# A change to a kernel

A Trainium2 kernel in raw Bass. Each change is traced through the code before it is run; then its result is given, and at the end why.

## The inputs

From the reference program:

~~~python
D_MODEL = 2048
BATCH = 1
SEQ = 256
DEPTH = 1
EPS = 1e-6
Q_BLOCK = 128
NEG = -1e30
MLA_HEADS = 8
MLA_Q_RANK = 512
MLA_KV_RANK = 256
MLA_NOPE = 128
MLA_ROPE = 64
MLA_V = 128
ROPE_THETA = 10000.0
NSA_HEADS = 16
NSA_KV_GROUPS = 2
NSA_HPG = NSA_HEADS // NSA_KV_GROUPS
NSA_DK = 64
NSA_DV = 64
CMP_LEN = 32
CMP_STRIDE = 16
CMP_HIDDEN = 256
SEL_LEN = 64
SEL_TOPK = 16
WINDOW = 512
FORCE_BONUS = 1e4
NSA_KV_WIDTH = NSA_KV_GROUPS * (NSA_DK + NSA_DV)
MIX_WIDTH = MLA_HEADS * MLA_V + NSA_HEADS * NSA_DV
MLP_HIDDEN = 4 * D_MODEL
IN_SIZES = (MLA_Q_RANK, MLA_KV_RANK, MLA_ROPE, NSA_HEADS * NSA_DK,
            NSA_KV_WIDTH, NSA_KV_WIDTH, NSA_KV_WIDTH, 3 * NSA_HEADS)
IN_WIDTH = sum(IN_SIZES)
kernel_name = "hybrid_mla_nsa_block"
_drawn_inputs = setup_inputs
def setup_inputs(seed: int = 0) -> dict:
    key = jax.random.key(seed)
    ks = jax.random.split(key, 24)
    f32 = jnp.float32
    def w(k, shape, fan_in):
        return jax.random.normal(k, shape, f32) * (fan_in ** -0.5)
    def gain(k, shape):
        return 1.0 + 0.02 * jax.random.normal(k, shape, f32)
    L = DEPTH
    return {
        "x": jax.random.normal(ks[0], (BATCH, SEQ, D_MODEL), f32),
        "positions": jnp.broadcast_to(jnp.arange(SEQ, dtype=jnp.int32), (BATCH, SEQ)),
        "attn_norm_w": gain(ks[1], (L, D_MODEL)),
        "w_in": w(ks[2], (L, D_MODEL, IN_WIDTH), D_MODEL),
        "mla_q_norm_w": gain(ks[3], (L, MLA_Q_RANK)),
        "mla_w_uq": w(ks[4], (L, MLA_Q_RANK, MLA_HEADS * (MLA_NOPE + MLA_ROPE)), MLA_Q_RANK),
        "mla_kv_norm_w": gain(ks[5], (L, MLA_KV_RANK)),
        "mla_w_ukv": w(ks[6], (L, MLA_KV_RANK, MLA_HEADS * (MLA_NOPE + MLA_V)), MLA_KV_RANK),
        "cmp_pos_k": 0.1 * jax.random.normal(ks[7], (L, CMP_LEN, NSA_DK), f32),
        "cmp_pos_v": 0.1 * jax.random.normal(ks[8], (L, CMP_LEN, NSA_DV), f32),
        "cmp_w1_k": w(ks[9], (L, CMP_LEN * NSA_DK, CMP_HIDDEN), CMP_LEN * NSA_DK),
        "cmp_w2_k": w(ks[10], (L, CMP_HIDDEN, NSA_DK), CMP_HIDDEN),
        "cmp_w1_v": w(ks[11], (L, CMP_LEN * NSA_DV, CMP_HIDDEN), CMP_LEN * NSA_DV),
        "cmp_w2_v": w(ks[12], (L, CMP_HIDDEN, NSA_DV), CMP_HIDDEN),
        "mla_out_norm_w": gain(ks[13], (L, MLA_HEADS * MLA_V)),
        "nsa_out_norm_w": gain(ks[14], (L, NSA_HEADS * NSA_DV)),
        "w_o": w(ks[15], (L, MIX_WIDTH, D_MODEL), MIX_WIDTH),
        "mlp_norm_w": gain(ks[16], (L, D_MODEL)),
        "w_up": w(ks[17], (L, D_MODEL, MLP_HIDDEN), D_MODEL),
        "w_down": w(ks[18], (L, MLP_HIDDEN, D_MODEL), MLP_HIDDEN),
        "final_norm_w": gain(ks[19], (D_MODEL,)),
    }
def setup_inputs(seed=0):
    import zlib
    import numpy as np
    out = dict(_drawn_inputs(seed))
    spreads = {}
    factors = {'mla_q_norm_w': 5.986,
     'mla_kv_norm_w': 3.747,
     'cmp_pos_k': 8.0,
     'mla_out_norm_w': 5.162,
     'nsa_out_norm_w': 5.519,
     'mlp_norm_w': 3.818,
     'final_norm_w': 2.929}
    for name, (base, spread) in spreads.items():
        noise = np.random.default_rng([zlib.crc32(name.encode()), seed]).standard_normal(out[name].shape)
        drawn = base * np.exp(spread * noise) if base else spread * noise
        out[name] = __import__('jax').numpy.asarray(drawn.astype(out[name].dtype))
    for name, factor in factors.items():
        out[name] = (out[name] * factor).astype(out[name].dtype)
    return out
~~~

## The kernel

This version passes the check below. Parts that the changes do not touch are left out, as marked.

~~~python
from contextlib import ExitStack
import numpy as np
import concourse.bass as bass
from concourse import mybir
F32 = mybir.dt.float32
F32R = mybir.dt.float32r
I32 = mybir.dt.int32
ALU = mybir.AluOpType
ACT = mybir.ActivationFunctionType
AX = mybir.AxisListType
P = 128
T, D = 256, 2048
TT = T // P
KT = D // P
EPS = 1e-6
QR, KVR, NOPE, ROPE, MH, MV = 512, 256, 128, 64, 8, 128
NH, NG, DK = 16, 2, 64
CMP_LEN, CMP_STRIDE, CMP_HID = 32, 16, 256
NC = (T - CMP_LEN) // CMP_STRIDE + 1
# ... lines 20 to 22 left out
CW = 832
BW = 816
OFF_Q = CW
OFF_B = CW + NH * DK
MLA_SCALE = float(NOPE + ROPE) ** -0.5
NSA_SCALE = float(DK) ** -0.5
HALF = ROPE // 2
SLOPE = [float(np.float32(2.0 ** (-8.0 / NH)) ** (h + 1)) for h in range(NH)]
BIG = 1e30
SEEN = 3 * P
# ... lines 33 to 38 left out
PRM = dict(attn=0, mlp=16, c=32, y=38, posk=54, posv=70)
NPRM = 86
C_IN, B_IN, UQ_PE, UQ_NOPE, UKV_K, UKV_V, WO_M, WO_N, MLP0 = 0, 8, 16, 17, 19, 20, 33, 41, 49
CMP = (21, 23, 25, 27)
A_IN = (22, 24, 26, 28, 29, 30, 31, 32)
RAW, SPLIT = 4, 2
# ... lines 45 to 48 left out
def split_slot(c):
    return (c + 1) % SPLIT
STEPS = [("mla", h, h, 0) for h in range(MH)]
for _u in range(MH, 16):
    _a = 2 * (_u - MH)
    STEPS += [("slc", _u, _a, 0), ("win", _u, _a, 1), ("slc", _u, _a + 1, 0), ("win", _u, _a + 1, 1), ("cmp", _u, _a, 2)]
NMLA = MH
LAG = 3
LASTSTEP = {s[1]: i for i, s in enumerate(STEPS)}
SOFT = {i: n for n, i in enumerate([i for i, s in enumerate(STEPS) if s[0] != "cmp"])}
# ... lines 59 to 81 stand in the diff
    for _n in range(4):
        PLAN += [("q", (_c, _n))] + {0: [("hi", (_c + 1, 0))], 1: [("lo", (_c + 1, 0)), ("hi", (_c + 1, 1))],
                                     2: [("lo", (_c + 1, 1))]}.get(_n, []) + _step(_s)
        _s += 1
assert _s > len(STEPS) + LAG + 1
HALVED = [i[0] for kind, i in PLAN if kind == "hi" and i[1] == 0]
FREED = list(range(CMP[0], A_IN[3]))
TURNS = ((0, 1, 2, 3), (4, 5, 6, 7))
def build(nc, a, out):
    with ExitStack() as ctx:
        def seq(base, *specs):
            made = []
            for name, shape, dt in specs:
                made.append(nc.alloc_sbuf_tensor_at(name, shape, dt, offset=base))
                base += (4 * int(np.prod(shape[1:])) + 31) // 32 * 32
            return (*made, base)
        X_AT = (nc.sbuf_base + 31) // 32 * 32
        xT, Y_AT = seq(X_AT, ("xT", [P, 2, KT, T], F32R))
        yT, W_AT = seq(Y_AT, ("yT", [P, 16, 2, T], F32R))
        w_hi, w_lo, raw, F_AT = seq(W_AT, ("w_hi", [P, SPLIT, 2048], F32R), ("w_lo", [P, SPLIT, 2048], F32R),
                                    ("raw", [P, RAW, 2048], F32))
        YN_AT = Y_AT + 4 * 8 * 2 * T
        cT, _ = seq(YN_AT, ("cT", [P, 2, 6, T], F32R))
# ... lines 105 to 108 left out
        kcT, e = seq(KC_AT, ("kcT", [P, 4, T], F32))
        assert e <= W_AT
        h1a, h1b, e = seq(KC_AT, ("h1a", [2 * NC, 2, CMP_HID], F32), ("h1b", [2 * NC, 2, CMP_HID], F32))
        assert e <= W_AT
        sink, kd, e = seq(Y_AT, ("sink", [P, D], F32), ("kd", [P, 8, TT, 2, DK], F32))
# ... lines 114 to 123 stand in the diff
            ("ssq", [P, 16], F32), ("root_w", [P, 4], F32))
        (posf, posi, den, scl, nmax, cden, cmx, cgate, valid, invf, gates, dist, mask, cdist, cdi, kv_sb, k2h, probT,
         sq, sqacc, w2k, w2v, kc2, vcmp, prm, M_AT) = seq(
            A_AT, ("posf", [P, TT], F32), ("posi", [P, TT], I32), ("den", [P, 40, 2], F32), ("scl", [P, 40, 2], F32),
            ("nmax", [P, 40, 2], F32), ("cden", [P, NH * TT], F32), ("cmx", [P, NH * TT], F32),
            ("cgate", [P, NH // 2, TT, 2], F32), ("valid", [P, TT], F32), ("invf", [P, HALF], F32),
            ("gates", [P, TT, 3 * NH], F32), ("dist", [P, SEEN], F32), ("mask", [P, SEEN], F32),
            ("cdist", [P, TT, NC], F32), ("cdi", [P, TT, NC], I32), ("kv_sb", [P, TT, BW], F32), ("k2h", [P, 4, T], F32R),
            ("probT", [P, 2, 512], F32), ("sq", [P, 2, T], F32),
            ("sqacc", [P, 2, T], F32), ("w2k", [P, 2, 2, DK], F32), ("w2v", [P, 2, DK], F32),
# ... lines 134 to 143 stand in the diff
        rtmp, blkf, e = seq(R_AT, ("rtmp", [P, 2, MH * HALF], F32), ("blkf", [P, 2, 16, 2 * NC], F32))
# ... lines 145 to 150 stand in the diff
        assert e <= R_AT
        sink2, e = seq(C_END, ("sink2", [P, D], F32))
        assert e <= Q_AT
        acc, hid, e = seq(A_AT, ("acc", [P, TT, D], F32), ("hid", [P, 8, T], F32))
        assert e <= M_AT, (e, M_AT)
        fw, hidZ, e = seq(X_AT, ("fw", [P, D], F32), ("hidZ", [P, 2, 8, T], F32R))
        assert e <= Y_AT
        ps = ctx.enter_context(nc.psum_tensor("ps", [P, 8, 512], F32))
        flat = ps[:, :, :].rearrange("p b n -> p (b n)")
        def bank(b, n=512, p0=0, p1=P):
            return ps[p0:p1, b, 0:n]
        def pairs(ap):
            return ap.rearrange("p (k t) -> p k t", k=2)
        def sems(*names):
            return [ctx.enter_context(nc.semaphore(n)) for n in names]
        x_in = sems("x_in0", "x_in1", "x_in2", "x_in3")
        x_first, = sems("x_first")
        raw_in = sems(*[f"raw_in{n}" for n in range(RAW)])
        prm0_in, prm_in, cst_in, w2_in, h_in, fw_in, stored = sems("prm0_in", "prm_in", "cst_in", "w2_in", "h_in", "fw_in", "stored")
        hi_done, half_hi, lo_done, w_used, w_half = sems("hi_done", "half_hi", "lo_done", "w_used", "w_half")
        first_done, head_in, head_hi, head_lo = sems("first_done", "head_in", "head_hi", "head_lo")
        act_free, dve_free = sems("act_free", "dve_free")
        pool_c, dve_c = sems("pool_c", "dve_c")
        consts, warm, tables, prm_t, wcols_ok = sems("consts", "warm", "tables", "prm_t", "wcols_ok")
        xt_t, xt_hi, xt_lo, ct_t, ct_hi, ct_lo = sems("xt_t", "xt_hi", "xt_lo", "ct_t", "ct_hi", "ct_lo")
        ssq_ok, rs_ok, ang_ok, sin_ok = sems("ssq_ok", "rs_ok", "ang_ok", "sin_ok")
        c_norm, kpe_ok, qpe_out, qpr_ok, qn_out, kn_out, v_out = sems(
# ... lines 178 to 185 stand in the diff
        bias_ok, score_t, score_m, exp_ok, prob_ok, pt_t, pt_out, o_t = sems(
            "bias_ok", "score_t", "score_m", "exp_ok", "prob_ok", "pt_t", "pt_out", "o_t")
        y_out, y_sq, y_hi, y_lo, sq_sum, ysum_t, ysum_ok, yr_ok, guessed = sems(
            "y_out", "y_sq", "y_hi", "y_lo", "sq_sum", "ysum_t", "ysum_ok", "yr_ok", "guessed")
        up_half, up_ok, up_high, hid_ok, acc0, merged, added, weighted, normed0, normed1, fsq, root_ok = sems(
            "up_half", "up_ok", "up_high", "hid_ok", "acc0", "merged", "added", "weighted", "normed0", "normed1", "fsq", "root_ok")
        ht_t, ht_hi, ht_lo, hd_hi, hd_lo = sems("ht_t", "ht_hi", "ht_lo", "hd_hi", "hd_lo")
        last_t, last_in, last_w, root0, root1 = sems("last_t", "last_in", "last_w", "root0", "root1")
        win = a["w_in"][0].rearrange("(k p) n -> p k n", p=P)
# ... lines 195 to 200 left out
        def chunk(c):
# ... lines 202 to 210 left out
                return [uq[:, k, h:h + 4, 0:NOPE] for k in range(4)], (4, 512)
            if c <= UKV_V:
                o = 0 if c == UKV_K else NOPE
                return [ukv[:, k, :, o:o + NOPE] for k in range(2)], (2, 1024)
            if c in CMP:
# ... lines 216 to 223 stand in the diff
                return [wo[:, k:k + 2, 1024 * n:1024 * n + 1024]], (2, 1024)
            m, j = (c - MLP0) // 4, (c - MLP0) % 4
            return [up[:, 4 * j:4 * j + 4, 0, m, :]], (4, 512)
        def columns(c, half):
            n = int(np.prod(chunk(c)[1]))
# ... lines 229 to 243 left out
        def _(sp):
# ... lines 245 to 249 left out
            for c in range(LOOP0):
                if c >= RAW:
                    sp.wait_ge(lo_done, c - RAW + 1)
# ... lines 253 to 265 left out
                if c == RAW - 1:
                    for src, row, n in TABLE:
                        sp.dma_start(prm[row - KT:row - KT + n, :], src).then_inc(prm_in, 16)
                    sp.dma_start(posi[:, :], a["positions"].rearrange("b (t p) -> p (b t)", p=P),
                                  allow_slow_non_contiguous=True).then_inc(cst_in, 16)
                    sp.dma_start(invf[:, :], a["inv_freq"].rearrange("(o d) -> o d", o=1).broadcast_to((P, HALF))).then_inc(cst_in, 16)
# ... lines 272 to 278 left out
            with sp.Fori(1, G) as g:
                for j in range(GC):
                    sp.wait_ge(lo_done, LOOP0 - GC + j - RAW + 1 + GC * g)
                    half, k = j // 8, j % 4
# ... lines 283 to 307 left out
        def _(pool):
# ... lines 309 to 338 left out
            pool.tensor_scalar(r1q[:, :], r1[:, :], -NSA_SCALE, None, ALU.mult).then_inc(rs_ok, 1)
            pool.wait_ge(guessed, 2)
            improve(rc[:, :], ssq[:, 2:6], root_w[:, :])
            pool.tensor_copy(root_w[:, :], rc[:, :]).then_inc(rs_ok, 1)
# ... lines 343 to 355 left out
            for t in range(TT):
                link(rotate(c_sb[:, t, QR + KVR:CW], kpe[:, t, 0:ROPE], 1, t))
                pool.tensor_copy(kpe[:, t, ROPE:2 * ROPE], kpe[:, t, 0:ROPE]).then_inc(kpe_ok, 1)
            pool.wait_ge(act_free, 4)
            for i, off in enumerate((0, 128, 64, 192, 256, 384, 512, 640)):
                src = kv_sb[:, :, off:off + DK].unsqueeze(2).broadcast_to((P, TT, 2, DK))
                pool.tensor_copy(kd[:, i, :, :, :], src).then_inc(kd_ok, 1)
            for t in range(TT):
# ... lines 364 to 369 stand in the diff
                pool.wait_ge(y_sq, u + 1)
                if u % MH == 0:
                    pool.tensor_copy(s, sq[:, u % 2, :]).then_inc(sq_sum, 1)
                else:
                    pool.wait_ge(sq_sum, u)
                    pool.tensor_tensor(s, s, sq[:, u % 2, :], ALU.add).then_inc(sq_sum, 1)
            def root_of_sums(part, dst):
# ... lines 377 to 393 stand in the diff
                for u in range(16):
                    if LASTSTEP[u] + LAG + 1 == i:
                        sum_squares(u)
                if i == LASTSTEP[MH] + LAG + 2:
# ... lines 398 to 403 left out
                pool.wait_ge(fsq, t + 1)
                pool.tensor_tensor(h_sb[:, t, 0:1024], h_sb[:, t, 0:1024], fw[:, 0:1024], ALU.mult).then_inc(weighted, 1)
            third = h_sb[:, 0, 1024:1536]
            pool.wait_ge(fsq, 3)
# ... lines 408 to 413 stand in the diff
            else:
                eng.wait_ge(w_used, last + 1)
        @block.scalar
        def _(act):
# ... lines 418 to 420 left out
            act.activation(sink[:, 0:1], ones[:, :], ACT.Copy).then_inc(warm, 1)
            act.wait_ge(warm, 1)
            def split_hi(c, half=None):
                act.wait_ge(raw_in[raw_slot(c)], 16 * loads(c))
                if half == 0 and c - SPLIT in FREED:
                    act.wait_ge(w_half, c - SPLIT - FREED[0] + 1)
                elif c >= SPLIT:
                    act.wait_ge(w_used, c - SPLIT + 1)
                w0, w1 = columns(c, half)
                act.activation(w_hi[:, split_slot(c), w0:w1], raw[:, raw_slot(c), w0:w1], ACT.Copy)\
                    .then_inc(half_hi if half == 0 else hi_done, 1)
            def split_hi_loop(j, g):
                act.wait_ge(raw_in[j % RAW], 16 * (LOADS0[j % RAW] + j // RAW + 1 - GC // RAW) + 16 * (GC // RAW) * g)
                act.wait_ge(w_used, LOOP0 + j - GC - SPLIT + 1 + GC * g)
                act.activation(w_hi[:, j % SPLIT, :], raw[:, j % RAW, :], ACT.Copy).then_inc(hi_done, 1)
            def x_hi(k):
                act.wait_ge(xt_t, k + 1)
                act.activation(xT[:, 0, k, :], bank(4 + k % 4, T), ACT.Copy, scale=wcols[:, k:k + 1]).then_inc(xt_hi, 1)
            def c_hi(k):
                act.wait_ge(ct_t, k + 1)
                act.activation(cT[:, 0, k, :], bank(k % 4, T), ACT.Copy,
                               scale=wcols[:, PRM["c"] + k:PRM["c"] + k + 1]).then_inc(ct_hi, 1)
# ... lines 443 to 491 left out
            for t in range(TT):
                sums_ready(act, t, 1, UQ_PE - 1)
                act.activation(kv_sb[:, t, :], flat[:, 2048 + 1024 * t:2048 + 1024 * t + BW], ACT.Copy,
                               scale=r1[:, t:t + 1]).then_inc(act_free, 1)
# ... lines 496 to 503 left out
            for i, b0 in ((0, 2), (1, 4)):
                act.wait_ge(w_used, UQ_NOPE + i + 1)
                for j in range(2):
                    act.activation(qnT[:, 4 * i + 2 * j:4 * i + 2 * j + 2, :], pairs(bank(b0 + j)), ACT.Copy,
                                   scale=-MLA_SCALE).then_inc(qn_out, 1)
                split_hi(20 + i)
            act.wait_ge(blk_f, 1)
            act.wait_ge(w_used, UKV_V + 1)
            act.activation(blk[:, 0, :, :, :].rearrange("p y k n -> p (y k n)"),
                           blkf[:, :, :, :].rearrange("p y k n -> p (y k n)"), ACT.Copy).then_inc(blk_hi, 1)
            def slot(i):
                j = i - LAG
                if 0 <= j < len(STEPS):
# ... lines 517 to 520 left out
                    act.activation(probT[0:r, j % 2, 0:w], bank(6, w, 0, r), ACT.Copy).then_inc(pt_out, 1)
                j = i - LAG - 1
                if j >= 0 and LASTSTEP[STEPS[j][1]] == j:
# ... lines 524 to 530 left out
                    act.activation(ysb[:, u % 2, :], bank(7, T), ACT.Copy).then_inc(y_out, 1)
                    act.wait_ge(y_out, u + 1)
                    act.activation(yT[:, u, 0, :], ysb[:, u % 2, :], ACT.Copy,
                                   scale=wcols[:, PRM["y"] + u:PRM["y"] + u + 1]).then_inc(y_hi, 1)
                    act.activation(sq[:, u % 2, :], ysb[:, u % 2, :], ACT.Square).then_inc(y_sq, 1)
                if i in SOFT:
                    n = SOFT[i]
                    act.wait_ge(score_m, n + 1)
# ... lines 539 to 542 left out
            for kind, i in PLAN:
# ... lines 544 to 547 left out
                elif i == "keys":
                    for j in range(2):
                        act.wait_ge(kv_t, j + 3)
                        act.activation(k2h[:, 2 * j:2 * j + 2, :], pairs(bank(j)), ACT.Copy).then_inc(k_hi, 1)
                elif i == "rotary":
                    for j in range(2):
                        act.wait_ge(qp_t, j + 1)
                        act.activation(qpT[:, 2 * j:2 * j + 2, :], pairs(bank(2 + j)), ACT.Copy).then_inc(qp_out, 1)
                elif i == "rotary_k":
                    act.wait_ge(qp_t, 3)
                    act.activation(kpT[:, :], bank(6, T), ACT.Copy).then_inc(qp_out, 1)
                elif i == "gelu":
                    act.wait_ge(w_used, CMP[3] + 1)
# ... lines 561 to 575 stand in the diff
                                   pc[:, :, :, :, :].rearrange("p i t e n -> p (i t e n)"), ACT.Exp, scale=-1.0).then_inc(cs_exp, 1)
            def turned_hi(k):
                act.wait_ge(ht_t, k + 1)
                act.activation(xT[:, 0, k, :], bank(4 + k % 4, T), ACT.Copy,
                               scale=wcols[:, PRM["mlp"] + k:PRM["mlp"] + k + 1]).then_inc(ht_hi, 1)
# ... lines 581 to 585 left out
            def move_up(half, b, last, before):
                act.wait_ge(w_used, last + 1)
                if before is not None:
                    act.wait_ge(hd_lo, before)
                act.activation(hid[:, 4 * half:4 * half + 4, :], ps[:, b:b + 4, 0:T], ACT.Copy).then_inc(up_half, 1)
            def hidden_hi(pair, n, before):
                act.wait_ge(hid_ok, n)
                act.wait_ge(w_used, before)
                act.activation(hidT[:, 0, 2 * pair:2 * pair + 2, :], hid[:, 2 * pair:2 * pair + 2, :], ACT.Copy).then_inc(hd_hi, 1)
# ... lines 595 to 619 left out
            def last_hidden_hi(pair):
                act.wait_ge(hid_ok, 2 * G - 1 + pair // 2)
                act.wait_ge(w_used, LOOP0 - GC + 12 + GC * (G - 1))
                act.activation(hidZ[:, 0, 2 * pair:2 * pair + 2, :], hid[:, 2 * pair:2 * pair + 2, :], ACT.Copy).then_inc(hd_hi, 1)
# ... lines 624 to 654 left out
        def _(dve):
# ... lines 656 to 660 left out
            def low(dst, src, high, scale=None):
                if scale is None:
                    return dve.tensor_tensor(dst, src, high.bitcast(F32), ALU.subtract)
                return dve.scalar_tensor_tensor(out=dst, in0=src, scalar=scale, in1=high.bitcast(F32), op0=ALU.mult, op1=ALU.subtract)
# ... lines 665 to 731 left out
            for c in range(10, 18):
                split_lo(c)
                if c == 11:
                    dve.wait_ge(rs_ok, 2)
# ... lines 736 to 745 left out
            dve.wait_ge(gexp, 1)
# ... lines 747 to 754 left out
            m.then_inc(gate_ok, 1)
            dve.wait_ge(gate_ok, 1)
# ... lines 757 to 773 left out
            dve.wait_ge(w_used, UKV_K + 1)
            for j in range(4):
                dve.tensor_copy(knT[:, 2 * j:2 * j + 2, :], pairs(bank(j))).then_inc(kn_out, 1)
            dve.wait_ge(w_used, UKV_V + 1)
            dve.tensor_copy(v_sb[:, 0, :], flat[:, 2048:3072]).then_inc(v_out, 1)
# ... lines 779 to 781 left out
            dve.tensor_copy(v_sb[:, 1, :], flat[:, 3072:4096]).then_inc(v_out, 1)
            STEP_OF = {n: i for i, n in SOFT.items()}
            def slot(i):
                if i in SOFT:
                    n = SOFT[i]
                    kind, u, h, branch = STEPS[i]
                    dve.wait_ge(score_t, n + 1)
                    if n > LAG:
                        dve.wait_ge(pt_t, STEP_OF[n - LAG - 1] + 1)
                    if kind == "mla":
# ... lines 792 to 798 stand in the diff
                    m.then_inc(score_m, 1)
                if i == LASTSTEP[MH] + LAG + 2:
                    mean_square(0, rm[:, :])
                if i - 1 in SOFT:
                    n = SOFT[i - 1]
                    kind, u, h, branch = STEPS[i - 1]
# ... lines 805 to 811 left out
                    dve.tensor_scalar(p[:, P:SEEN], p[:, P:SEEN], scl[:, n, 1:2], None, ALU.mult).then_inc(prob_ok, 1)
                j = i - LAG - 1
                if j >= 0 and LASTSTEP[STEPS[j][1]] == j:
                    u = STEPS[j][1]
                    dve.wait_ge(y_hi, u + 1)
                    low(yT[:, u, 1, :], ysb[:, u % 2, :], yT[:, u, 0, :], wcols[:, PRM["y"] + u:PRM["y"] + u + 1]).then_inc(y_lo, 1)
            def mean_square(part, dst):
                dve.wait_ge(ysum_t, part + 1)
                square = ssq[:, 6 + 2 * part:8 + 2 * part]
                dve.tensor_scalar(square, ps[:, 7, 256:258], 1.0 / (MH * MV), EPS, ALU.mult, ALU.add).then_inc(ysum_ok, 1)
                dve.wait_ge(ysum_ok, part + 1)
                guess(dst, square).then_inc(guessed, 1)
            def add_attention(part, n, group, last):
# ... lines 825 to 827 left out
                for t in range(TT):
                    sums_ready(dve, t, group, last)
                    if part:
                        dve.wait_ge(dve_free, 2 * n + t + 1)
# ... lines 832 to 837 stand in the diff
                if kind == "lo":
                    split_lo(*i)
                elif kind == "s":
                    slot(i)
                elif i == "keys":
                    for j in range(2):
                        dve.wait_ge(k_hi, j + 1)
                        low(k2l[:, 2 * j:2 * j + 2, :], pairs(bank(j)), k2h[:, 2 * j:2 * j + 2, :]).then_inc(kv_out, 1)
# ... lines 846 to 853 left out
                elif i == "turn":
                    dve.wait_ge(g_t, 1)
                    dve.tensor_scalar(h1T[:, :, :].rearrange("p k n -> p (k n)"), bank(6, 4 * 2 * NC), 0.5, None, ALU.mult).then_inc(g_turned, 1)
                elif i == "project":
                    dve.wait_ge(k_t, 1)
                    both = ps[:, 7, 0:2 * NC].rearrange("p (g n) -> p g n", g=NG)
# ... lines 860 to 875 stand in the diff
                    part = flat[:, 1024:2048].rearrange("p (r two n) -> p r two n", two=2, n=NC + 1)
                    link(dve.tensor_tensor(rows, part[:, :, 1, 0:NC], cbias[:, :, :, :, :].rearrange("p i t e n -> p (i t e) n"), ALU.add))
                    dve.tensor_tensor(rows, part[:, :, 0, 0:NC], rows, ALU.add).then_inc(cs_in, 1)
                    dve.wait_ge(cs_in, 1)
                    link(dve.tensor_reduce(cmx[:, :], rows, AX.X, ALU.min))
                    dve.tensor_tensor(rows, rows, cmx[:, :].unsqueeze(2).broadcast_to((P, NH * TT, NC)), ALU.subtract).then_inc(cs_sub, 1)
                elif i == "weigh":
# ... lines 883 to 886 left out
                    dve.tensor_tensor(rows, rows, cden[:, :].unsqueeze(2).broadcast_to((P, NH * TT, NC)), ALU.mult).then_inc(pc_ok, 1)
# ... lines 888 to 892 left out
            def turned_lo(k):
                dve.wait_ge(ht_hi, k + 1)
                low(xT[:, 1, k, :], bank(4 + k % 4, T), xT[:, 0, k, :], wcols[:, PRM["mlp"] + k:PRM["mlp"] + k + 1]).then_inc(ht_lo, 1)
# ... lines 896 to 907 left out
            def add_down(n, group, last, before):
                for t in range(TT):
# ... lines 910 to 913 left out
                    dve.tensor_tensor(o, flat[:, c0:c0 + 1024], o, ALU.add).then_inc(dve_free, 1)
# ... lines 915 to 979 left out
            def last_add(t, c0, c1):
                o = h_sb[:, t, c0:c1]
                b0 = 2048 + 1024 * t - 1024
# ... lines 983 to 1022 left out
        def _(pe):
# ... lines 1024 to 1047 left out
            LOW, HIGH = (0, 1024), (2048, 3072)
            def stream(c, tiles, k0, base, start, stop, free=None, only=None):
                pe.wait_ge(lo_done, c + 1)
                products(split_slot(c), chunk(c)[1], lambda part, b, t: tiles(part, k0 + b, t), base, start, stop, free, only, c in FREED)
            def of_x(part, k, t):
# ... lines 1053 to 1128 left out
            def heads(c, banks, nheads, k0, nk):
# ... lines 1130 to 1139 left out
                m.then_inc(w_used, 1)
            pe.wait_ge(ct_lo, 6)
            pe.wait_ge(lo_done, UQ_PE + 1)
# ... lines 1143 to 1150 left out
            m.then_inc(w_used, 1)
# ... lines 1152 to 1154 left out
            def turn_kd(j, b):
                pe.wait_ge(kd_ok, 2 * j + 2)
# ... lines 1157 to 1168 left out
            pe.wait_ge(lo_done, UKV_V + 1)
# ... lines 1170 to 1178 left out
            m.then_inc(w_used, 1)
            def sum_over_features(part):
                pe.wait_ge(sq_sum, MH * (part + 1))
                pe.wait_ge(y_out, MH * (part + 1))
                for t in range(TT):
                    m = pe.matmul(ps[:, 7, 256 + t:257 + t], sqacc[:, part, P * t:P * t + P], ones[:, :], start=True, stop=True)
                m.then_inc(ysum_t, 1)
            SPANS = ((0, 0, P), (P, P, SEEN))
            def score(i):
                if i in SOFT:
                    n = SOFT[i]
# ... lines 1190 to 1197 stand in the diff
                        if kind == "mla":
# ... lines 1199 to 1211 stand in the diff
                        pe.wait_ge(pt_out, j)
                    kind, u, h, branch = STEPS[j]
                    if kind == "cmp":
                        pe.wait_ge(pc_ok, 1)
                        for e in range(2):
# ... lines 1217 to 1226 left out
                if 0 <= j < len(STEPS):
                    kind, u, h, branch = STEPS[j]
# ... lines 1229 to 1240 left out
                    else:
# ... lines 1242 to 1244 left out
                        else:
                            e = h % 2
                            o, first, last = ps[64 * e:64 * e + 64, 7, 0:T], branch == 0, False
                            off = 256 * (1 + branch) + 128 * (h // 8) + DK
                            v = [kv_sb[:, t, off:off + DK] for t in range(TT)]
# ... lines 1250 to 1257 stand in the diff
                    j = A_IN.index(c)
# ... lines 1259 to 1265 stand in the diff
                        pe.wait_ge(v_out, 1)
                    pe.wait_ge(lo_done, i + 1)
                    y, half, s = CMP.index(i) // 2, CMP.index(i) % 2, split_slot(i)
                    o = ps[0:2 * NC, 4 + y, 0:CMP_HID]
                    for b in range(8):
# ... lines 1271 to 1275 left out
                        if b == 3:
                            m.then_inc(w_half, 1)
                    m.then_inc(w_used, 1)
                elif kind == "q":
                    c, quarter = i
                    n, j, part = (c - WO_M) // 4, (c - WO_M) % 4, (c - WO_M) // 8
                    def free(t, n=n):
                        if n:
# ... lines 1284 to 1289 stand in the diff
                elif kind == "s":
                    slot(i)
                elif i == "keys":
                    for j in range(2):
# ... lines 1294 to 1318 left out
                elif i == "project":
                    pe.wait_ge(g_turned, 1)
                    pe.wait_ge(w2_in, 48)
                    for k in range(2):
                        pe.matmul(ps[:, 7, 0:2 * NC], w2k[:, k, :, :].rearrange("p c d -> p (c d)"), h1T[:, k, :],
                                  start=k == 0, stop=k == 1)
                    for g in range(NG):
                        for k in range(2):
# ... lines 1327 to 1348 stand in the diff
                    sum_over_features(1)
            def turn_h(k):
                if k >= 4:
                    pe.wait_ge(ht_lo, k - 3)
# ... lines 1353 to 1355 left out
            for c in range(WO_N + 4, MLP0):
                n, j = (c - WO_N) // 4, (c - WO_N) % 4
                stream(c, of_y, 8 + 2 * j, LOW, j == 0, j == 3, lambda t: pe.wait_ge(dve_free, 2 + 2 * n + t + 1))
# ... lines 1359 to 1364 left out
            def stream_loop(j, g, tiles, k0, base, start, stop, free=None):
                pe.wait_ge(lo_done, LOOP0 - GC + j + 1 + GC * g)
                products(j % SPLIT, (2, 1024), lambda part, b, t: tiles(part, k0 + b, t), base, start, stop, free)
            def of_hidden(part, k, t):
                return hidT[:, part, k, P * t:P * t + P]
            def up_products(slot, k0, b0, start, stop, free=None):
# ... lines 1371 to 1381 stand in the diff
                    pe.wait_ge(ht_lo, 4 * j + 4)
                pe.wait_ge(lo_done, MLP0 + j + 1)
                up_products(split_slot(MLP0 + j), 4 * (j % 4), 4 * (j // 4), j % 4 == 0, j % 4 == 3,
                            lambda f: pe.wait_ge(dve_free, 7 + f // 2))
# ... lines 1386 to 1388 left out
            with pe.Fori(1, G) as g:
                for j in range(GC):
# ... lines 1391 to 1394 left out
                    if j // 4 % 2 == 0:
                        pe.wait_ge(lo_done, LOOP0 - GC + j + 1 + GC * g)
# ... lines 1397 to 1413 left out
            def last_block(t, j, n0):
                high, low = (w_hi[:, j % SPLIT, :], w_lo[:, j % SPLIT, :]) if j == 6 else (w_end[:, 0, :], w_end[:, 1, :])
# ... lines 1416 to 1423 left out
            for j in (6, 7):
                pe.wait_ge(lo_done, LOOP0 - GC + j + 1 + GC * G)
                for n0 in (0, 512):
                    m = last_block(0, j, n0)
            m.then_inc(first_done, 1)
# ... lines 1429 to 1449 left out
~~~

## The check

Each version is built for the chip and then run in the instruction-level simulator with its race detector on. The run must end, and the outputs must be finite and agree with the reference within bounds. A version can fail by a data race, a semaphore race, a deadlock, NaN or inf, wrong values, a read of memory that it has not written, or a refusal by the build. The simulator fills memory that was never written with NaN and refuses most reads of bytes that still belong to an earlier tile.

## Change 1, to the kernel above

~~~diff
--- before.py
+++ after.py
@@ -59,23 +59,23 @@
 PLAN = [("k", "keys"), ("k", "rotary")]
 for _c in range(CMP[0], A_IN[3] + 1):
     PLAN += [("w", _c)] + [(part, (_c + 1, half)) for half in range(2) for part in ("hi", "lo")]
-    PLAN += {CMP[1]: [("k", "rotary_k")], CMP[3]: [("k", "gelu")], A_IN[3]: [("k", "turn")]}.get(_c, [])
+    PLAN += {CMP[1]: [("k", "rotary_k"), ("k", "rows")], CMP[2]: [("c", 0)], CMP[3]: [("k", "gelu")], A_IN[3]: [("k", "turn")]}.get(_c, [])
 _s = 0
 for _c in A_IN[4:]:
     PLAN += [("q", (_c, 0)), ("q", (_c, 1)), ("hi", (_c + 1, None))]
-    PLAN += [("k", "project")] if _s == 0 else []
-    PLAN += [("s", _s), ("q", (_c, 2)), ("q", (_c, 3)), ("lo", (_c + 1, None))]
-    PLAN += [("k", "queries")] if _c == WO_M - 1 else []
-    PLAN += [("s", _s + 1)]
+    PLAN += [("k", "project"), ("c", 1)] if _s == 0 else []
+    PLAN += [("s", _s), ("q", (_c, 2)), ("q", (_c, 3)), ("lo", (_c + 1, None)), ("s", _s + 1)]
     _s += 2
 assert _s == NMLA
-PLAN += [("k", "turn_q"), ("s", NMLA), ("k", "scores"), ("s", NMLA + 1), ("k", "soft")]
-_s = NMLA + 2
+PLAN += [("k", "out"), ("s", NMLA), ("q", (WO_M, 0)), ("hi", (WO_M + 1, 0)), ("c", 2), ("s", NMLA + 1), ("q", (WO_M, 2)),
+         ("lo", (WO_M + 1, 0)), ("c", 3), ("hi", (WO_M + 1, 1)), ("k", "scores"), ("s", NMLA + 2), ("k", "soft"), ("q", (WO_M, 1)),
+         ("lo", (WO_M + 1, 1)), ("s", NMLA + 3), ("k", "weigh"), ("q", (WO_M, 3))]
+_s = NMLA + 4
 def _step(s):
     if s > len(STEPS) + LAG:
         return [("k", "norm_n")] if s == len(STEPS) + LAG + 1 else []
-    return [("s", s)] + ([("k", "weigh")] if s == NMLA + 3 else [])
-for _c in range(WO_M, WO_N + 4):
+    return [("s", s)]
+for _c in range(WO_M + 1, WO_N + 4):
     if _c in (WO_M + 4, WO_N):
         PLAN += [("k", "add")] + _step(_s)
         _s += 1
@@ -114,10 +114,12 @@
         assert e <= YN_AT
         hidT, w_end, e = seq(Y_AT, ("hidT", [P, 2, 8, T], F32R), ("w_end", [P, 2, 2048], F32R))
         assert e <= W_AT
-        q_sb, q2, bias_h, cbias, pc, e = seq(
-            X_AT, ("q_sb", [P, TT, NH * DK], F32), ("q2", [P, 2, NH // 2, T], F32R), ("bias_h", [P, 2, SEEN], F32),
+        q2b, qfb, cbias, pc, e = seq(
+            X_AT, ("q2b", [P, 2, NH // 4, T], F32R), ("qfb", [P, 2, 2, T], F32),
             ("cbias", [P, NH // 2, TT, 2, NC], F32), ("pc", [P, NH // 2, TT, 2, NC], F32))
         assert e <= Y_AT
+        bias_odd, e = seq(Y_AT + 4 * 15 * 2 * T, ("bias_odd", [P, SEEN], F32))
+        assert e <= W_AT
         ident, wcols, ones, r1, r1q, rc, rm, rn, ssq, root_w, A_AT = seq(
             F_AT, ("ident", [P, P], F32), ("wcols", [P, NPRM], F32), ("ones", [P, 1], F32), ("r1", [P, TT], F32),
             ("r1q", [P, TT], F32), ("rc", [P, 4], F32), ("rm", [P, TT], F32), ("rn", [P, TT], F32),
@@ -134,10 +136,14 @@
             ("kc2", [P, NG, 2, NC + 1], F32R), ("vcmp", [NC, NG, DK], F32), ("prm", [NPRM - KT, P], F32))
         cs, angs, angk, L_AT = seq(M_AT, ("cs", [P, 2, TT * HALF], F32), ("angs", [P, 2, TT * HALF], F32),
                                    ("angk", [P, 2, TT * HALF], F32))
-        qpe, k2l, C_END = seq(L_AT, ("qpe", [P, TT, MH * ROPE], F32), ("k2l", [P, 4, T], F32R))
+        bias_even, e = seq(M_AT, ("bias_even", [P, SEEN], F32))
+        assert e <= L_AT
+        k2l, qpe, C_END = seq(L_AT, ("k2l", [P, 4, T], F32R), ("qpe", [P, TT, MH * ROPE], F32))
+        q2a, Q2_END = seq(C_END - 4 * TT * MH * ROPE, ("q2a", [P, 2, NH // 4, T], F32R))
         c_sb, e = seq(L_AT, ("c_sb", [P, TT, CW], F32))
         assert e <= C_END
         qpr, v_sb, Q_AT = seq(C_END, ("qpr", [P, TT, MH * ROPE], F32), ("v_sb", [P, TT, MH * MV], F32))
+        assert Q2_END <= C_END + 4 * TT * MH * ROPE
         qnT, knT, qpT, kpT, kpe, R_AT = seq(
             Q_AT, ("qnT", [P, MH, T], F32), ("knT", [P, MH, T], F32), ("qpT", [P, 4, T], F32), ("kpT", [P, T], F32),
             ("kpe", [P, TT, 2 * ROPE], F32))
@@ -145,6 +151,9 @@
         assert e <= nc.sbuf_usable_end
         ysb, prob, e = seq(R_AT, ("ysb", [P, 2, T], F32), ("prob", [P, LAG + 1, SEEN], F32))
         assert e <= nc.sbuf_usable_end, (e, nc.sbuf_usable_end)
+        qfa, _ = seq(R_AT + 4 * 2 * T, ("qfa", [P, 2, T], F32))
+        rrow, e = seq(R_AT - 4 * T, ("rrow", [P, T], F32))
+        assert e == R_AT
         di, prm0, _ = seq(L_AT, ("di", [P, SEEN], I32), ("prm0", [KT, P], F32))
         x_sb, _ = seq(C_END, ("x_sb", [P, TT, D], F32))
         h_sb, e = seq(Q_AT, ("h_sb", [P, TT, D], F32))
@@ -178,8 +187,8 @@
             "c_norm", "kpe_ok", "qpe_out", "qpr_ok", "qn_out", "kn_out", "v_out")
         kv_t, kv_out, qp_t, qp_out, blk_f, blk_hi, blk_ok = sems(
             "kv_t", "kv_out", "qp_t", "qp_out", "blk_f", "blk_hi", "blk_ok")
-        kd_ok, gexp, gate_ok, q_in, q_t, q_hi, q_lo, k_hi = sems(
-            "kd_ok", "gexp", "gate_ok", "q_in", "q_t", "q_hi", "q_lo", "k_hi")
+        kd_ok, gexp, gate_ok, q_in, q_hi, q_lo, k_hi, rbc_ok, rr_t, rr_ok = sems(
+            "kd_ok", "gexp", "gate_ok", "q_in", "q_hi", "q_lo", "k_hi", "rbc_ok", "rr_t", "rr_ok")
         g_sq, g_in, g_th, g_ok, g_t, g_turned, k_t, k_ok = sems(
             "g_sq", "g_in", "g_th", "g_ok", "g_t", "g_turned", "k_t", "k_ok")
         cs_t, cs_in, cs_sub, cs_exp, pc_ok, cb_ok = sems("cs_t", "cs_in", "cs_sub", "cs_exp", "pc_ok", "cb_ok")
@@ -216,8 +225,8 @@
                 j = CMP.index(c)
                 return [cw1[j // 2][:, 8 * (j % 2):8 * (j % 2) + 8, :]], (8, CMP_HID)
             if c < WO_M:
-                k = 2 * A_IN.index(c)
-                return [win[:, k:k + 2, OFF_Q:OFF_B]], (2, 1024)
+                part, k = A_IN.index(c) // 2, 8 * (A_IN.index(c) % 2)
+                return [win[:, k:k + 8, OFF_Q + 256 * part:OFF_Q + 256 * part + 256]], (8, 256)
             if c < MLP0:
                 part, n, j = (c - WO_M) // 8, (c - WO_M) // 4 % 2, (c - WO_M) % 4
                 k = 8 * part + 2 * j
@@ -364,6 +373,8 @@
                 pool.wait_ge(qpe_out, t + 1)
                 link(rotate(qpe[:, t, :], qpr[:, t, :], MH, t))
                 pool.tensor_copy(scl[:, 0, :], ones[:, 0:1].broadcast_to((P, 2))).then_inc(qpr_ok, 1)
+            for t in range(TT):
+                pool.tensor_copy(sq[:, 0, P * t:P * t + P], r1q[:, t:t + 1].broadcast_to((P, P))).then_inc(rbc_ok, 1)
             def sum_squares(u):
                 part = u // MH
                 s = sqacc[:, part, :]
@@ -377,17 +388,19 @@
                 pool.wait_ge(guessed, 3 + part)
                 improve(dst, ssq[:, 6 + 2 * part:8 + 2 * part], root_w[:, 0:2])
                 pool.tensor_copy(root_w[:, 0:2], dst).then_inc(yr_ok, 1)
+            pool.wait_ge(q_lo, 2)
             made = 0
             for i in range(len(STEPS) + LAG + 1):
+                if i == NMLA - 4 or i < len(STEPS) and STEPS[i][0] == "slc":
+                    if i == NMLA - 4:
+                        pool.wait_ge(g_turned, 1)
+                    while made < min(NH, STEPS[max(i, NMLA)][2] + 2):
+                        if made >= 2:
+                            pool.wait_ge(score_m, NMLA + 2 * made - 2)
+                        pool.tensor_scalar((bias_even, bias_odd)[made % 2][:, :], dist[:, :], SLOPE[made], None, ALU.mult).then_inc(bias_ok, 1)
+                        made += 1
                 if i == NMLA:
                     pool.wait_ge(w_used, WO_M)
-                if i < len(STEPS) and STEPS[i][0] == "slc":
-                    while made < min(NH, STEPS[i][2] + 2):
-                        if made >= 2:
-                            pool.wait_ge(score_m, NMLA + 2 * made - 2)
-                        pool.tensor_scalar(bias_h[:, made % 2, :], dist[:, :], SLOPE[made], None, ALU.mult).then_inc(bias_ok, 1)
-                        made += 1
-                if i == NMLA:
                     for h in range(NH):
                         m = pool.tensor_scalar(cbias[:, h // 2, :, h % 2, :], cdist[:, :, :], SLOPE[h], None, ALU.mult)
                     m.then_inc(cb_ok, 1)
@@ -408,6 +421,9 @@
             link(pool.tensor_tensor(third, third, fw[:, 1024:1536], ALU.mult))
             pool.wait_ge(root0, 1)
             pool.tensor_scalar(third, third, rc[:, 0:1], None, ALU.mult).then_inc(last_w, 1)
+        def queries(part):
+            high = (q2a, q2b)[part // 2][:, :, 2 * (part % 2):2 * (part % 2) + 2, :]
+            return high, qfa[:, :, :] if part < 2 else qfb[:, part % 2, :, :]
         def sums_ready(eng, t, group, last):
             if t == 0:
                 eng.wait_ge(first_done, group + 1)
@@ -561,15 +577,12 @@
                     act.activation(h1a[:, :, :], ps[0:2 * NC, 4:6, 0:CMP_HID], ACT.Square).then_inc(g_sq, 1)
                     act.wait_ge(g_in, 1)
                     act.activation(h1c[:, :, :], h1b[:, :, :], ACT.Tanh, scale=float(np.sqrt(2 / np.pi))).then_inc(g_th, 1)
-                elif i == "queries":
-                    sums_ready(act, 0, 2, WO_M - 1)
-                    act.activation(q_sb[:, 0, :], flat[:, 0:1024], ACT.Copy, scale=r1q[:, 0:1]).then_inc(q_in, 1)
-                elif i == "turn_q":
-                    for j in range(4):
-                        act.wait_ge(q_t, j + 1)
-                        for e in range(2):
-                            r = slice(64 * e, 64 * e + 64)
-                            act.activation(q2[r, e, 2 * j:2 * j + 2, :], pairs(ps[r, (j + 2) % 4, :]), ACT.Copy).then_inc(q_hi, 1)
+                elif kind == "c":
+                    act.wait_ge(q_in, i + 1)
+                    high, full = queries(i)
+                    for e in range(2):
+                        r = slice(64 * e, 64 * e + 64)
+                        act.activation(high[r, e, :, :], full[r, :, :], ACT.Copy).then_inc(q_hi, 1)
                 elif i == "soft":
                     act.wait_ge(cs_sub, 1)
                     act.activation(pc[:, :, :, :, :].rearrange("p i t e n -> p (i t e n)"),
@@ -792,7 +805,7 @@
                         bias = mask[:, :]
                     else:
                         dve.wait_ge(bias_ok, h + 1)
-                        bias = bias_h[:, h % 2, :]
+                        bias = (bias_even, bias_odd)[h % 2][:, :]
                     for q, (x, y) in enumerate(((0, P), (P, SEEN))):
                         m = dve.tensor_tensor_reduce(prob[:, n % (LAG + 1), x:y], ps[:, 4 + n % 2, x:y], bias[:, x:y], 1.0, 3e38,
                                                      ALU.add, ALU.min, nmax[:, n, q:q + 1])
@@ -832,6 +845,9 @@
                     o = h_sb[:, t, 1024 * n:1024 * n + 1024]
                     dve.scalar_tensor_tensor(out=o, in0=flat[:, 1024 * t:1024 * t + 1024], scalar=r[:, t:t + 1], in1=o,
                                              op0=ALU.mult, op1=ALU.add).then_inc(dve_free, 1)
+            def scale_queries(part):
+                dve.wait_ge(w_used, A_IN[2 * part + 1] + 1)
+                dve.tensor_tensor(queries(part)[1], pairs(bank(part)), rrow[:, :].unsqueeze(1).broadcast_to((P, 2, T)), ALU.mult).then_inc(q_in, 1)
             added_half = 0
             rows = pc[:, :, :, :, :].rearrange("p i t e n -> p (i t e) n")
             for kind, i in PLAN:
@@ -860,16 +876,21 @@
                     link(dve.tensor_copy(kc2[:, :, 0, 0:NC], both))
                     low(kc2[:, :, 1, 0:NC], both, kc2[:, :, 0, 0:NC])
                     dve.tensor_copy(vcmp[:, :, :], ps[0:NC, 7, 64:64 + NG * DK].rearrange("p (g d) -> p g d", g=NG)).then_inc(k_ok, 1)
-                elif i == "queries":
-                    sums_ready(dve, 1, 2, WO_M - 1)
-                    dve.wait_ge(rs_ok, 2)
-                    dve.tensor_scalar(q_sb[:, 1, :], flat[:, 1024:2048], r1q[:, 1:2], None, ALU.mult).then_inc(q_in, 1)
-                elif i == "turn_q":
-                    for j in range(4):
-                        for e in range(2):
-                            r, other = slice(64 * e, 64 * e + 64), slice(64 - 64 * e, 128 - 64 * e)
-                            dve.wait_ge(q_hi, 2 * j + e + 1)
-                            low(q2[other, e, 2 * j:2 * j + 2, :], pairs(ps[r, (j + 2) % 4, :]), q2[r, e, 2 * j:2 * j + 2, :]).then_inc(q_lo, 1)
+                elif i == "rows":
+                    dve.wait_ge(rr_t, 1)
+                    dve.tensor_copy(rrow[:, :], bank(7, T)).then_inc(rr_ok, 1)
+                    dve.wait_ge(rr_ok, 1)
+                elif i == "out":
+                    for part in (2, 3):
+                        scale_queries(part)
+                elif kind == "c":
+                    if i < 2:
+                        scale_queries(i)
+                    high, full = queries(i)
+                    for e in range(2):
+                        r, other = slice(64 * e, 64 * e + 64), slice(64 - 64 * e, 128 - 64 * e)
+                        dve.wait_ge(q_hi, 2 * i + e + 1)
+                        low(high[other, e, :, :], full[r, :, :], high[r, e, :, :]).then_inc(q_lo, 1)
                 elif i == "soft":
                     dve.wait_ge(cs_t, 1)
                     dve.wait_ge(cb_ok, 1)
@@ -1190,8 +1211,8 @@
                     kind, u, h, branch = STEPS[i]
                     if n >= 2:
                         pe.wait_ge(score_m, n - 1)
-                    if i == NMLA:
-                        pe.wait_ge(q_lo, 1)
+                    if kind != "mla" and h % 4 == 0:
+                        pe.wait_ge(q_lo, h // 2 + 2)
                     p0 = 64 * (h % 2)
                     for q, c0, c1 in SPANS:
                         o = ps[:, 4 + n % 2, c0:c1]
@@ -1199,13 +1220,12 @@
                             pe.matmul(o, qnT[:, h, q:q + P], knT[:, h, 0:c1 - c0], start=True, stop=False)
                             m = pe.matmul(o, qpT[p0:p0 + 64, h // 2, q:q + P], kpT[p0:p0 + 64, 0:c1 - c0], start=False, stop=True)
                         else:
-                            s = q2[:, h % 2, h // 2, q:q + P]
+                            s = (q2a, q2b)[h // 8][:, h % 2, h // 2 % 4, q:q + P]
                             pe.matmul(o, s, k2h[:, 2 * branch + h // 8, 0:c1 - c0], start=True, stop=False)
                             m = pe.matmul(o, s, k2l[:, 2 * branch + h // 8, 0:c1 - c0], start=False, stop=True)
                     m.then_inc(score_t, 1)
             def slot(i):
-                if i != NMLA:
-                    score(i)
+                score(i)
                 j = i - LAG
                 if 0 <= j < len(STEPS):
                     if j >= 1:
@@ -1250,8 +1270,26 @@
                         pe.matmul(o, v[0], p[:, 0:T], start=first, stop=False)
                         m = pe.matmul(o[:, P:T], v[1], p[:, T:SEEN], start=False, stop=last)
                     m.then_inc(o_t, 1)
-                if i == NMLA:
-                    score(i)
+            def q_products(c, only):
+                pe.wait_ge(lo_done, c + 1)
+                part, half, s = A_IN.index(c) // 2, A_IN.index(c) % 2, split_slot(c)
+                for quarter in range(4):
+                    if only not in (None, quarter):
+                        continue
+                    f = quarter % 2
+                    o = ps[:, part, T * f:T * f + T]
+                    for b in range(quarter // 2 * 4, quarter // 2 * 4 + 4):
+                        k = 8 * half + b
+                        w = slice(256 * b + P * f, 256 * b + P * f + P)
+                        pe.matmul(o, w_hi[:, s, w], xT[:, 0, k, :], start=k == 0 and f == 0, stop=False)
+                        m = pe.matmul(o, w_hi[:, s, w], xT[:, 1, k, :], start=False, stop=False)
+                        if c == WO_M - 1 and quarter == 3 and k == KT - 1:
+                            m.then_inc(first_done, 1)
+                        m = pe.matmul(o, w_lo[:, s, w], xT[:, 0, k, :], start=False, stop=k == KT - 1 and f == 1)
+                    if quarter == 1 and c in FREED:
+                        m.then_inc(w_half, 1)
+                if only in (None, 3):
+                    m.then_inc(w_used, 1)
             for kind, i in PLAN:
                 if kind in "wq" and (i in A_IN if kind == "w" else i[0] in A_IN):
                     c, quarter = (i, None) if kind == "w" else i
@@ -1259,7 +1297,7 @@
                     if j == 0:
                         pe.wait_ge(kv_out, 4)
                         pe.wait_ge(qp_out, 2)
-                    stream(c, of_x, 2 * j, LOW, j == 0, j == 7, None, quarter)
+                    q_products(c, quarter)
                 elif kind == "w":
                     if i == CMP[0]:
                         pe.wait_ge(blk_ok, 1)
@@ -1284,6 +1322,8 @@
                             pe.wait_ge(dve_free, 2 * n - 1 + t)
                         elif t:
                             pe.wait_ge(cs_in, 1)
+                        else:
+                            pe.wait_ge(q_in, 2)
                     if n % 2 == 0 and quarter == 0:
                         pe.wait_ge(y_lo, 8 * part + 2 * j + 2)
                     stream(c, of_y, 8 * part + 2 * j, LOW, j == 0, j == 3, free, quarter)
@@ -1327,22 +1367,20 @@
                             m = pe.matmul(ps[0:NC, 7, 64 + DK * g:64 + DK * g + DK], h1T[:, 2 + k, NC * g:NC * g + NC], w2v[:, k, :],
                                           start=k == 0, stop=k == 1)
                     m.then_inc(k_t, 1)
-                elif i == "turn_q":
-                    pe.wait_ge(q_in, 2)
-                    for j in range(4):
-                        for c in (2 * j, 2 * j + 1):
-                            for t in range(TT):
-                                o = T * (c % 2) + P * t
-                                m = pe.transpose(ps[:, (j + 2) % 4, o:o + P], q_sb[:, t, P * c:P * c + P], ident[:, :])
-                        m.then_inc(q_t, 1)
+                elif i == "rows":
+                    pe.wait_ge(rbc_ok, 2)
+                    for t in range(TT):
+                        m = pe.transpose(ps[:, 7, P * t:P * t + P], sq[:, 0, P * t:P * t + P], ident[:, :])
+                    m.then_inc(rr_t, 1)
                 elif i == "scores":
+                    pe.wait_ge(q_in, 4)
                     for c in range(NH // 2):
                         if c % 2 == 0:
-                            pe.wait_ge(q_lo, max(c + 2, 4))
+                            pe.wait_ge(q_lo, c + 2)
                         for t in range(TT):
                             for e in range(2):
                                 o = 1024 + 2 * (NC + 1) * (4 * c + 2 * t + e)
-                                m = pe.matmul(flat[:, o:o + 2 * (NC + 1)], q2[:, e, c, P * t:P * t + P],
+                                m = pe.matmul(flat[:, o:o + 2 * (NC + 1)], (q2a, q2b)[c // 4][:, e, c % 4, P * t:P * t + P],
                                               kc2[:, c // 4, :, :].rearrange("p two n -> p (two n)"), start=True, stop=True)
                     m.then_inc(cs_t, 1)
                 elif i == "norm_n":
@@ -1371,11 +1409,13 @@
                 for f in range(4):
                     if free is not None:
                         free(f)
+                    both = ps[:, b0 + f, :].rearrange("p (c t) -> p c t", c=2)
                     for b in range(4):
-                        w = slice(512 * b + P * f, 512 * b + P * f + P)
-                        pe.matmul(ps[:, b0 + f, :].rearrange("p (c t) -> p c t", c=2), w_hi[:, slot, w], xT[:, :, k0 + b, :],
+                        pe.matmul(both, w_hi[:, slot, 512 * b + P * f:512 * b + P * f + P], xT[:, :, k0 + b, :],
                                   start=start and b == 0, stop=False)
-                        m = pe.matmul(ps[:, b0 + f, 0:T], w_lo[:, slot, w], xT[:, 0, k0 + b, :], start=False, stop=stop and b == 3)
+                    for b in range(4):
+                        m = pe.matmul(ps[:, b0 + f, 0:T], w_lo[:, slot, 512 * b + P * f:512 * b + P * f + P], xT[:, 0, k0 + b, :],
+                                      start=False, stop=stop and b == 3)
                 m.then_inc(w_used, 1)
             for j in range(8):
                 if j < 4:
~~~

### Trace

1. Hunks, in order.
- PLAN: adds "rows", ("c",0..3) and "out"; drops "queries" and "turn_q". Chunk 33 runs its quarters as 0, 2, 1, 3.
- Layout: q2b/qfb replace q_sb/q2/bias_h at X_AT. bias_odd sits on yT[15], bias_even on cs/angs/angk, and k2l and qpe swap. q2a sits on qpe+qpr, qfa on prob, rrow on kpe.
- Semaphores: q_t goes; rbc_ok, rr_t, rr_ok come.
- Chunk: A_IN chunks become (8,256).
- Pool: r1q broadcast into sq[:,0], wait on q_lo, biases made earlier.
- ACT and DVE: "c" blocks, "rows", "out".
- PE: q_products, score waits, free() with q_in, "rows", "scores". up_products does its high products first.

2. Layout bytes.
- xT is 2·16·256·4 = 32768. q2b 8192 + qfb 4096 + cbias 1920 + pc 1920 = 16128, which fits.
- bias_odd is 1536 at offset 30720 of 32768. cs+angs+angk is 3·512 = 1536, exactly bias_even.
- qpe is 4096 and ends at C_END. q2a starts there with 8192 and ends at C_END+4096, the end of qpr, so v_sb is untouched.
- kpe is 2·128·4 = 1024, so rrow ends at R_AT. All printed asserts hold.

3. q_products arithmetic. Chunk 22 is part 0, half 0; chunk 24 is part 0, half 1. Quarter 0 is f=0, b=0..3; quarter 1 is f=1, b=0..3; quarters 2 and 3 are b=4..7.
- Output is `ps[:, part, T*f:T*f+T]`, 128 features by 256 tokens. Only k=0, f=0 has start.
- Does f=1 accumulate on old data? The Trainium skill's PSUM page says a first matmul clears written bits over the whole bank and later matmuls overwrite where the bit is clear. The f=1 columns are first touched after that start, so they overwrite. This closes.
- w_half follows quarter 1, when columns 0..1023 (b=0..3) have been read, which matches a half-0 split of an (8,256) chunk. w_used comes once, after quarter 3.
- first_done goes on one matmul only (c=32, quarter 3, k=15), and m is reassigned before w_used. Group 2's increment is kept for later sums_ready counts.

4. Scale row. Pool writes sq[:,0,128t+j] = r1q[p,t]; the transpose gives rrow[.,128t+p] = r1q[p,t], the right per-token scale.
- Bank 7: was v_sb[:,1] still being read from banks 6 and 7? PE waits `kv_out, 4` at chunk 22, and DVE raises that after its v_sb copies. "rows" comes after chunk 23, so this closes.
- rrow over kpe: the kpe transposes of "rotary_k" precede on PE, and matmuls complete in program order, so rr_t covers them.
- sq[:,0] is next written by ACT in slot 4. ACT passed `q_in, 1` first, and DVE raised that after rr_t.

5. Parts 0 and 1. DVE waits w_used 25 for part 0 and 29 for part 1, the last chunk of each.
- qfa is rewritten for part 1 after DVE waited q_hi 2, so ACT's part-0 reads are over. DVE's first prob write (slot 0) follows c 1, with q_hi 4 waited.
- qfa also covers blkf. Its readers feed blk_ok, awaited by PE at chunk 21, before w_used 25.
- Is low() legal? Its SBUF inputs full[r] and high[r] share a start partition (0 or 64).

6. Parts 2 and 3: do their buffers hit live xT? qfb starts 8192 into X_AT, over xT[:,0,8..11], which chunk 32 reads (k=8..15).
- scale_queries(2) waits only w_used 31. But "out" comes after DVE's slot 7, which waited score_t 8. PE issues score(7) after q(32,3), and matmuls complete in order, so chunk 32 is done.
- q2b is written after q_in 3. cbias waits w_used 33. This closes.

7. q2a over qpe/qpr. ACT writes it in c 0, after passing qp_t 2 in "rotary"; DVE writes after q_hi. Pool's qpe reads precede qpr_ok and hence the PE turn. Closed.

8. k2l/qpe swap over c_sb (6656 bytes from L_AT). c_sb's rotary columns lie at 3072–3328 (t=0) and 6400–6656 (t=1).
- k2l now covers the first. It is written after kd_ok, which Pool raises after both rotations.
- qpe[:,1], at 6144–8192, now covers the t=1 columns; formerly it covered the t=0 ones. Does its writer wait kpe_ok 2? The writer's lines are left out, so the verdict cannot rest on it. A wait of t+1 or 2 suffices; a wait of 1 would not.

9. Biases. At i=4 Pool waits g_turned 1 and makes heads 0 and 1.
- If h1b lies under yT[15], its readers (tanh and the gelu product) precede g_turned. KC_AT and h1T's place are in left-out lines.
- Head 2 waits score_m 10 = 8 MLA + both branches of head 0. Head 15 waits score_m 8+2·15−2 = 36, that is, head 13 done. yT[15] is written in slot 51, past step 46, the last reader of bias_odd.
- bias_even lies over cs, whose last reader is Pool's own linked rotation.

10. Score indices. h=0 waits q_lo 2, h=4 waits 4, h=8 waits 6, h=12 waits 8: one pair of increments per four heads. `(q2a, q2b)[h // 8][:, h % 2, h // 2 % 4]` matches queries(): part p holds pairs 2p and 2p+1. "scores" at c=6 waits 8.

11. Deadlock around chunk 33. PE order: s8, q0, s9, q2, scores, s10, q1, s11, q3.
- Would q2 wait cs_in before scores? free(t) guards t=1. The old stream raised w_half for FREED chunks against a first-half split, and q1 is placed after "soft"; both fit t = quarter % 2. The stepping of products itself is left out. On that reading q0 and q2 write banks 0 and 1, guarded by q_in 2, while scores owns banks 2 and 3, guarded by q_in 4.
- DVE: out, s8, c2, s9, lo(34,0), c3, s10, soft. c2 needs ACT's c2, which needs only q_in 3. PE's scores needs q_lo 8 from c3, which needs s9's score_t 10, already issued. DVE s10 needs PE s10, which follows scores. No cycle.
- cs_in for q1 comes from DVE's soft, which needs cb_ok. Pool reaches i=8 with w_used 33 and y_sq up to 4, all available.
- Pool's `q_lo, 2` needs rbc_ok, issued earlier on Pool.

12. Plan counts. `_s` starts at 12; chunks 34..44 add 44 and the two adds 2, giving 58 > 52. The part-0 add comes with `_s` = 24, past slot 17. Chunk 44 starts at `_s` = 54, past slot 51, where y[15] is made. Chunk 33 needs y_lo 2, met by slot 5.

13. up_products. The first high matmul covers all 512 columns with start, so the later low products accumulate. Only the summation order differs.

14. Weighing. Correction to step 6's weight: the w_used 31 wait alone would not protect xT; score_t 8 does. The riskiest printed access is scale_queries(2) into qfb, closed by `dve.wait_ge(score_t, n + 1)` in slot 7. The open residue is qpe[:,1] over c_sb and the unseen places near bias_odd, either of which would be a data race. No printed line fails, so the forecast is a pass.

Verdict before the run: it passes the check (chance of passing: 75 in 100).

### Result

The version failed with a data race.

~~~text
RaceCondition: Single-core race (core 0)
WRITE(prob_123) without proper synchronization with prior op READ(qfa_124) which is DVE instruction #126, but this WRITE is only synchronized with DVE instructions through #125.
Prior Instruction I-2025 : DVE TensorTensor wait:S[q_hi]>=3 out=[dt.float32r@q2a_111_set+131584:[[2048, 64], [1, 512]]] in=[dt.float32@qfa_124_set:[[512, 64], [1, 512]], dt.float32@q2a_111_set+512:[[2048, 64], [1, 512]]] op=AluOpType.subtract  update:S[q_lo]++1
Current Instruction I-2029 : DVE TENSOR_TENSOR_REDUCE_ADD_MIN wait:S[score_t]>=1 out=[dt.float32@prob_123_set:[[1536, 128], [1, 128]], dt.float32@nmax_84_set:[[80, 128], [1, 1]]] in=[dt.float32@ps_set+2048:[[4096, 128], [1, 128]], dt.float32@mask_92_set:[[384, 128], [1, 128]], 300000000000000000000000000000000000000, 1] isa_opcode=174 verify=True op_name=TENSOR_TENSOR_REDUCE_ADD_MIN rd1_en=True subdim=0 shape=CustomDveShape.TTSS imm2=0.0 row=1 perf_max=0 stateful=False 
~~~

## Trying a fix

The message sets two DVE instructions against each other. I-2025 is the e = 0 `low` of ("c", 1): it waits `q_hi` 3, reads `qfa` and raises `q_lo`. I-2029 is the `tensor_tensor_reduce` of slot 0, writing `prob[:, 0, 0:P]`. The change puts `qfa` at `R_AT + 4 * 2 * T`, where `prob` begins, so 1536 of its 2048 bytes are prob slot 0. Step 5 cleared this by `q_hi` 4, which covers only ACT's reads; program order does not complete DVE's own. `score_t` 1 does not either: PE issues slot 0 after chunk 29's quarters 0 and 1, whose `lo_done` came before ("c", 1). DVE must wait on its own `q_lo`. Placed at the end of each "c" block, the wait also covers `scale_queries(1)` rewriting `qfa` after part 0's reads.

~~~diff
--- before.py
+++ after.py
@@ -892,4 +892,5 @@
                         dve.wait_ge(q_hi, 2 * i + e + 1)
                         low(high[other, e, :, :], full[r, :, :], high[r, e, :, :]).then_inc(q_lo, 1)
+                    dve.wait_ge(q_lo, 2 * i + 2)
                 elif i == "soft":
                     dve.wait_ge(cs_t, 1)
~~~

Each "c" block raises `q_lo` twice, so the counts 2, 4, 6 and 8 are reached by instructions already issued, and no cycle arises. Later increments come from DVE after the wait, so they race with nothing. At 4, both halves' reads of `qfa` are complete before slot 0 writes `prob`. No byte or other count changes. The remaining risk is a later fault hidden so far, around chunk 33, `qfb` over xT or `bias_odd` over yT[15]; the printed waits appear to cover these. Chance of passing: 82 in 100.

The patched version passed the check.

The run confirms that waits on DVE's own `q_lo` remove the race; no later fault appeared. It was not run on a chip. The patch cures the fault but orders more than it needs: the waits after parts 2 and 3 guard no early reuse of `qfb`, and the one after part 0 likely repeats what `w_used` 29 gives. The whole change is kept. None of the four waits was tested alone. The try called `bias_odd` and chunk 33 covered by printed waits, but `KC_AT` and the body of `products` stand in left-out lines, so for those two the pass is the evidence.

## Why change 1 failed

The message shows the rule for two DVE instructions: queue order alone does not count. Before the change, `q_sb` and `q2` lay at `X_AT`, so no DVE read of queries touched the bytes of `prob`.

Likely only the checker objects. By the Trainium skill's VectorE page (a model), the e = 1 subtraction's SBUF inputs start in quadrant 2 and the reduce's `mask` input in quadrant 0, so it is held until earlier Vector instructions finish.

The trace in hindsight. Step 5 went wrong: "DVE's first prob write (slot 0) follows c 1, with q_hi 4 waited." It took issue order for completion order.

The printed lines showed it: slot 0 waits `score_t` 1, `if n > LAG` is false, the score wait on `q_lo` applies only to `kind != "mla"`, and Pool's `pool.wait_ge(q_lo, 2)` covers part 0 alone.

The same step overlooked DVE's part-0 reads before `qfa` is rewritten. There the printed `w_used` 29 wait likely supplies the order, through `lo_done` 29, whose splits follow c 0 on DVE, but the step did not show it.

Step 14 then ranked `qfb` as the riskiest access and named `qpe[:,1]` over `c_sb` and the places near `bias_odd` as residues. The message names none of them, and the patched version passes with all left alone. Step 2 checked that the buffers fit, not who still reads the shared bytes.

To carry over. When a change lays a temporary over a buffer that the same engine writes next, look for an explicit drain, or for a wait that cannot pass until that engine's own last read is complete: on the read's increment, on that of a later compute instruction of the same engine, or on another engine's increment that itself comes after such a wait. For two DVE instructions, a wait that covers only another engine's reads, or queue order alone, does not satisfy this checker.
